# A change to a kernel

A Trainium2 kernel in Tile. Each change is traced through the code before it is run; then its result is given, and at the end why.

## The inputs

From the reference program:

~~~python
D_MODEL = 1024
BATCH = 1
SEQ = 1024
DEPTH = 2
DEC_BATCH = 8
DEC_SEQ = 8
PAST_LEN = 256
PAGE_SIZE = 128
N_A_LAYERS = DEPTH // 2
N_B_LAYERS = DEPTH - N_A_LAYERS
SSM_GROUP = 16
N_GROUPS = D_MODEL // SSM_GROUP
SSM_STATE = 64
SSM_CHUNK = 128
DT_MIN = 1e-3
DT_MAX = 1e-1
N_HEADS = 8
HEAD_DIM = 64
V_DIM = 2 * HEAD_DIM
QK_WIDTH = N_HEADS * 2 * HEAD_DIM
V_WIDTH = N_HEADS * V_DIM
D_FF = 2816
CONV_W = 3
Q_BLOCK = 128
NORM_EPS = 1e-6
kernel_name = 'yoco_s5_diffattn_convffn_step'
~~~

The reference program's inputs, by name, type and shape:

~~~text
x_prompt: float32 [1, 1024, 1024]
x_sample: float32 [8, 8, 1024]
state_ssm_re: float32 [1, 8, 64, 64]
state_ssm_im: float32 [1, 8, 64, 64]
state_conv: float32 [2, 8, 2, 5632]
cache_k: float32 [20, 128, 8, 128]
cache_v: float32 [20, 128, 8, 128]
page_table: int32 [8, 2]
a_pre_g: float32 [1, 1024]
a_post_g: float32 [1, 1024]
ssm_lam_re: float32 [1, 64, 64]
ssm_lam_im: float32 [1, 64, 64]
ssm_log_dt: float32 [1, 64]
ssm_b_re: float32 [1, 64, 64, 16]
ssm_b_im: float32 [1, 64, 64, 16]
ssm_c_re: float32 [1, 64, 16, 64]
ssm_c_im: float32 [1, 64, 16, 64]
ssm_d: float32 [1, 1024]
glu_w: float32 [1, 1024, 2048]
kv_norm_g: float32 [1024]
w_k: float32 [1024, 1024]
w_v: float32 [1024, 1024]
b_pre_g: float32 [1, 1024]
b_post_g: float32 [1, 1024]
w_q: float32 [1, 1024, 1024]
lam_q1: float32 [1, 64]
lam_k1: float32 [1, 64]
lam_q2: float32 [1, 64]
lam_k2: float32 [1, 64]
sub_g: float32 [1, 128]
w_o: float32 [1, 1024, 1024]
f_pre_g: float32 [2, 1024]
f_post_g: float32 [2, 1024]
w_up: float32 [2, 1024, 5632]
conv_w: float32 [2, 3, 5632]
conv_b: float32 [2, 5632]
w_down: float32 [2, 2816, 1024]
~~~

## The kernel

This version passes the check below. Parts that the changes do not touch are left out, as marked.

~~~python
import math
from contextlib import ExitStack
import concourse.bass as bass
import concourse.tile as tile
from concourse import mybir
from concourse.bass import ds, ts
from concourse.masks import make_identity
from concourse._compat import with_exitstack
F32 = mybir.dt.float32
BF16 = mybir.dt.bfloat16
F32R = mybir.dt.float32r
I32 = mybir.dt.int32
AF = mybir.ActivationFunctionType
ALU = mybir.AluOpType
AX = mybir.AxisListType
PSUM = bass.MemoryType.PSUM
DRAM = bass.MemoryType.DRAM
P = 128
D = 1024
KT = D // P
SEQ = 1024
NB = 8
NQ = 8
TS = NB * NQ
T = SEQ + TS
NTT = SEQ // P
G = 64
C = 16
S = 64
L = 8
NCH = SEQ // L
NU = NCH + NB
FF = 2816
F2 = 2 * FF
NF = FF // P
NH = 8
HD = 64
VD = 128
PAST = 256
EPS = 1e-6
LAM_INIT = 0.8 - 0.6 * math.exp(-0.3 * 1)
MAGIC = 12582912.0
RSQ_MAGIC = float(0x5F3759DF - (1 << 22) - (1 << 30))
TWO_PI = 6.283185
HALF_PI = 1.5707963
NSPL = ((0, 384), (384, 384), (768, 320))
def bc(ap, axis, n):
    a = ap.unsqueeze(axis)
    shp = list(a.shape)
    shp[axis] = n
    return a.broadcast_to(shp)
def consts():
    import numpy as np
    r = np.arange(P)
    h, j, q = r // 16, (r // 8) % 2, r % 8
    rows = np.stack([8.0 * 2.0 ** -(h + 1.0), q, j == 0, j == 1], axis=1).astype(np.float32)
    sel = ((h * NQ + q)[:, None] == np.arange(NH * NQ)[None, :]).astype(np.float32)
    return {"c_rows": rows, "c_sel": sel}
@with_exitstack
def trunk_kernel(ctx, tc, I, O):
    nc = tc.nc
    V = nc.vector
    A = nc.scalar
    PE = nc.tensor
    GP = nc.gpsimd
    uid = [0]
    def nm(s):
        uid[0] += 1
        return f"{s}_{uid[0]}"
    cpool = ctx.enter_context(tc.tile_pool(name="cpool", bufs=1))
    pspool = ctx.enter_context(tc.tile_pool(name="pspool", bufs=1, space=PSUM))
    dpool = ctx.enter_context(tc.tile_pool(name="dpool", bufs=1, space=DRAM))
    xpool = ctx.enter_context(tc.tile_pool(name="xpool", bufs=1, side="right"))
    def psum(tag="mm"):
        return pspool.tile([P, 512], F32, tag=tag, name=nm(tag), bufs=5 if tag == "mm" else 3)
    def psum_t():
        return psum("tr")
    def ctile(shape, tag, dtype=F32):
        return cpool.tile(shape, dtype, tag=tag, name=tag)
# ... lines 80 to 88 left out
    x1d = dpool.tile([T, D], F32, tag="x1d", name="x1d")
    def flat(t, n=512):
        return t[:, 0:n]
    def rstd_from(pool, ss, n, parts, tag, n_mean=D, bufs=None):
        kw = {"bufs": bufs} if bufs else {}
        v = pool.tile([P, n], F32, tag=tag + "v", name=nm("rv"), **kw)
        s = pool.tile([P, n], F32, tag=tag + "s", name=nm("rs"), **kw)
        r = pool.tile([P, n], F32, tag=tag + "r", name=nm("rr"), **kw)
        p = slice(0, parts)
        V.tensor_scalar(v[p], ss, -0.5 / n_mean, -0.5 * EPS, op0=ALU.mult, op1=ALU.add)
        V.tensor_scalar(r[p].bitcast(I32), v[p].bitcast(I32), -0.5, RSQ_MAGIC, op0=ALU.mult, op1=ALU.add)
        for _ in range(3):
            if n == 1:
                V.scalar_tensor_tensor(s[p], r[p], r[p], v[p], op0=ALU.mult, op1=ALU.mult)
            else:
                V.tensor_tensor(s[p], r[p], r[p], ALU.mult)
                V.tensor_tensor(s[p], s[p], v[p], ALU.mult)
            V.scalar_tensor_tensor(r[p], s[p], 1.5, r[p], op0=ALU.add, op1=ALU.mult)
        return r
    xh = xpool.tile([P, KT, T], F32R, tag="xT_hi", name="xT_hi")
    xl = xpool.tile([P, KT, T], F32R, tag="xT_lo", name="xT_lo")
    def split_evac(hi_ap, lo_ap, ps_ap, scale=None):
        if scale is None:
            A.copy(hi_ap, ps_ap)
            V.tensor_tensor(lo_ap, ps_ap, hi_ap.bitcast(F32), ALU.subtract)
        else:
            A.mul(hi_ap, ps_ap, scale)
            V.scalar_tensor_tensor(lo_ap, ps_ap, scale, hi_ap.bitcast(F32), op0=ALU.mult, op1=ALU.subtract)
    def pexp(pool, out, x, shape, tag):
        def pt(shp, t, dtype=F32):
            return pool.tile(shp, dtype, tag=t, name=nm(t))
# ... lines 120 to 125 left out
        V.tensor_scalar(n, xc, 1.4426950408889634, MAGIC, op0=ALU.mult, op1=ALU.add)
        V.tensor_scalar(n, n, MAGIC, None, op0=ALU.subtract)
# ... lines 128 to 132 left out
        V.tensor_scalar(p2, n, 127.0, 8388608.0, op0=ALU.add, op1=ALU.mult)
        V.scalar_tensor_tensor(out, q, 1.0, p2.bitcast(F32), op0=ALU.add, op1=ALU.mult)
    def s5():
        with ExitStack() as c5:
            small = c5.enter_context(tc.tile_pool(name="s5small", bufs=1, side="right"))
            keep = c5.enter_context(tc.tile_pool(name="s5keep", bufs=1))
            def kt_(shape, tag):
                return (keep if tag in ("Dt", "Yt") else small).tile(shape, F32, tag=tag, name=tag)
            xp = I["x_prompt"][0].rearrange("(k j) d -> k j d", j=L)
            xq = I["x_sample"]
            xsd = dpool.tile([TS, D], F32, tag="xsd", name="xsd")
            def smp(w):
                gw = P // NB * C
                return xsd[:, w * gw : (w + 1) * gw].rearrange("(b j) (g c) -> g b j c", j=L, c=C)
# ... lines 147 to 160 left out
            with tc.tile_pool(name="s5prep", bufs=1, reuse_waits="tile") as pr:
                def pt(shape, tag, dtype=F32):
                    return pr.tile(shape, dtype, tag=tag, name=tag)
# ... lines 164 to 235 left out
                R = pt([G, 10, S], "R")
# ... lines 237 to 266 left out
                NT = pt([G, 4, L, 2, S], "NT")
# ... lines 268 to 286 left out
                EX = pt([G, 4, 2, S], "EX")
# ... lines 288 to 293 left out
                for j in range(L):
                    xj = pr.tile([P, D], F32, tag="xj", name=nm("xj"), bufs=4)
# ... lines 296 to 342 left out
            bp = c5.enter_context(tc.tile_pool(name="s5blk", bufs=2, reuse_waits="tile"))
            up = c5.enter_context(tc.tile_pool(name="s5unit", bufs=2, reuse_waits="tile"))
            BG = 8
            NBK = G // BG
# ... lines 347 to 349 left out
            zs2 = bp.tile([2 * 32, L, P], F32, tag="zs", name="zs2", bufs=1)
            def bt_(tag, bufs=None):
                return bp.tile([P, BG, P], F32, tag=tag, name=nm(tag), **({"bufs": bufs} if bufs else {}))
            def angles(b):
                gs = slice(b * BG, (b + 1) * BG)
                cosT, sinT = bt_("cosT", 3), bt_("sinT", 3)
                GP.tensor_tensor(sinT, bc(Ex[:, 3, gs], 2, NCH), bc(kk, 1, BG), ALU.mult)
                V.tensor_scalar(cosT, sinT, MAGIC, None, op0=ALU.add)
                A.activation(cosT, cosT, AF.Identity, bias=mmagic)
                GP.tensor_tensor(sinT, cosT, sinT, ALU.subtract)
                A.activation(cosT, sinT, AF.Abs)
                A.activation(sinT, sinT, AF.Sin, scale=sgn2pi)
                A.activation(cosT, cosT, AF.Sin, bias=halfpi, scale=-TWO_PI)
                trig[b] = (cosT, sinT)
            def block_in(b):
                chs = slice(b * P, (b + 1) * P)
                xg = bt_("xg")
                zk = bp.tile([P, L, P], F32, tag="zk", name=nm("zk"), bufs=3)
                zs = zs2[32 * (b % 2) : 32 * (b % 2) + NB]
                nc.sync.dma_start(zk, xp[:, :, chs])
                for j in range(L):
                    A.mul(v4(xg)[:, :, j], zk[:, j].rearrange("p (g c) -> p g c", c=C), rs[:, j : j + 1])
                return xg, zk, zs
            def tables(b):
                gs = slice(b * BG, (b + 1) * BG)
                def tb(w):
                    return Dt[:, w, :, gs].rearrange("p j g -> p g j").unsqueeze(3).broadcast_to([P, BG, L, C])
                def yb(w):
                    return Yt[:, w, :, gs].rearrange("p c g -> p g c").unsqueeze(2).broadcast_to([P, BG, L, C])
                gn, cl, cw = bt_("gn"), bt_("cl"), bt_("cw")
# ... lines 380 to 399 left out
            def ut(tag, w=P, bufs=2):
                return up.tile([P, 3, w], F32, tag=tag, name=nm(tag), bufs=bufs)
            units = [(b, u0, min(3, BG - u0)) for b in range(NBK) for u0 in range(0, BG, 3)]
            live = {}
            def stage_t(k):
# ... lines 405 to 407 left out
                U = ut("U", NU, 3)
# ... lines 409 to 428 left out
            def stage_s(k):
# ... lines 430 to 445 left out
                E = ut("E")
# ... lines 447 to 499 left out
            def block(b):
                blocks[b] = block_in(b)
                yield
                yield from tables(b)
# ... lines 504 to 508 left out
            LA = 2
            AT = 0
            BST = (2, 2, 2, 2, 2, 2)
# ... lines 512 to 534 left out
            fs = up.tile([G, 2, S], F32, tag="fs", name="fs", bufs=1)
            ft = up.tile([G, 2, S], F32, tag="ft", name="ft", bufs=1)
# ... lines 537 to 552 left out
            gs_ = up.tile([P, 2, 4, S], F32, tag="gs_", name="gs_", bufs=1)
            gt_ = up.tile([P, 2, 4, S], F32, tag="gt_", name="gt_", bufs=1)
            lre = bc(l4[:, 0], 1, 4)
            lim = bc(l4[:, 1], 1, 4)
            V.tensor_tensor(gs_[:, 0], pv[:, :, 0], lre, ALU.mult)
            V.tensor_tensor(gt_[:, 0], pv[:, :, 1], lim, ALU.mult)
# ... lines 559 to 564 left out
    wstack = ExitStack()
    pools = {}
    ORDER = [NTT] + list(range(NTT))
    ORDER_U = [0, 3, 1, 4, 2, 5, 6, NTT, 7]
    def open_dense():
        pools["w"] = wstack.enter_context(tc.tile_pool(name="wpool", bufs=1, reuse_waits="tile"))
        pools["ph"] = wstack.enter_context(tc.tile_pool(name="phase", bufs=1, reuse_waits="tile"))
    def close_dense():
        wstack.close()
        pools.clear()
    NWX = 11
    def wslot(name, dtype=F32):
        c = pools["wc"] = (pools.get("wc", -1) + 1) % NWX
        return pools["w"].tile([P, 1024], dtype, tag=f"wx{c}", name=nm(name), bufs=1)
    def load_w(parts, gains=None):
        wp = pools["w"]
        raw = wp.tile([P, 1024], F32, tag="raw", name=nm("raw"), bufs=2)
        hi, lo = wslot("whi", F32R), wslot("wlo", F32R)
        for view, src in parts:
# ... lines 584 to 591 left out
    NACC, NGR = 14, 5
    def slot(tag, shape=None, dtype=F32):
        al = {"gx": "acc", "post": "acc", "junk": "gr"}
        shp, bufs = {"acc": ([P, 2 + SEQ + NB * 10], NACC), "gx": ([P, 4, 2 * P], NACC), "gr": ([P, 512], NGR),
                     "xr": ([P, D], 2), "junk": ([P, D], NGR), "post": ([P, D], NACC),
                     "cvo": ([P, 4, 18], 2), "cpar": ([P, 2 * NF, 20], 1), "ss": ([P, 1], 4)}[tag]
        tag = al.get(tag, tag)
        return pools["ph"].tile(shape or shp, dtype, tag=tag, name=nm(tag), bufs=bufs)
    def mm3(out, lh, ll, rh, rl, start, stop, skip=False):
        kw = {"skip_group_check": True} if skip else {}
        PE.matmul(out, lh, rh, start=start, stop=False, **kw)
        PE.matmul(out, lh, rl, start=False, stop=False, **kw)
        PE.matmul(out, ll, rh, start=False, stop=stop, **kw)
    def tokens(tt):
        return (tt * P, P) if tt < NTT else (SEQ, TS)
    def row_bcast(src):
        t = slot("post")
        nc.sync.dma_start(t, src.partition_broadcast(P))
        return t
    def col_gain(src, tag):
        t = pools["ph"].tile([P, KT], F32, tag=tag, name=tag, bufs=1)
        nc.sync.dma_start(t, src.rearrange("(kt p) -> p kt", p=P))
        return t
    def square_sum(y, n):
        junk = slot("junk", dtype=BF16)
        ss = slot("ss")
        A.activation(junk[0:n], y, AF.Square, accum_out=ss[0:n])
        return ss[0:n]
    def rms_rstd(t, n):
        return rstd_from(pools["ph"], square_sum(t, n), 1, n, "n1", bufs=4)
    def tail_a(y, tt, post, xsrc, xdst, last=False):
        t0, n = tokens(tt)
        xr = slot("xr")
        nc.sync.dma_start(xr[0:n], xsrc(tt))
        halves = (slice(512, D), slice(0, 512)) if last else (slice(0, D),)
        ss = square_sum(y, n)
        for hs in halves:
            (V if last else GP).tensor_tensor(y[:, hs], y[:, hs], post[0:n, hs], ALU.mult)
        r = rstd_from(pools["ph"], ss, 1, n, "n1", bufs=4)
        for hs in halves:
            V.scalar_tensor_tensor(y[:, hs], y[:, hs], r[0:n], xr[0:n, hs], op0=ALU.mult, op1=ALU.add)
            nc.sync.dma_start(xdst(tt)[:, hs], y[:, hs])
    def tail_n(y, tt):
        n = tokens(tt)[1]
        r = rms_rstd(y, n)
        A.mul(y, y, r[0:n])
    def transposed(y, n):
        ps = psum_t()
        for c in range(4):
            PE.transpose(ps[:, c * n : (c + 1) * n], y[:, c * P : (c + 1) * P], ident[0:n, 0:n])
        return ps[:, 0 : 4 * n].rearrange("p (c t) -> p c t", c=4)
    def tail_b(y, tt, scale=None):
        t0, n = tokens(tt)
        for h in range(2):
            split_evac(xh[:, 4 * h : 4 * h + 4, t0 : t0 + n], xl[:, 4 * h : 4 * h + 4, t0 : t0 + n],
                       transposed(y[:, 512 * h : 512 * h + 512], n), scale)
    HT = 384
    class Combos:
        def __init__(self):
            self.tiles = [slot("acc", [P, 3, HT], F32R) for _ in range(8)]
        def view(self, s, part, kt, n=1):
            t, a = divmod(4 * s + kt, 3)
            return self.tiles[4 * part + t][:, a : a + n]
        def rhs(self, s, kt):
            return [self.view(s, part, kt)[:, 0] for part in range(2)]
        def store(self, s, t, c0):
            k = 0
            while k < 4:
                n = min(3 - (4 * s + k) % 3, 4 - k)
                hi, lo = [self.view(s, part, k, n)[:, :, c0 : c0 + P] for part in range(2)]
                split_evac(hi, lo, t[:, k : k + n])
                k += n
        def pair(self, ya, yb, tt):
            t0 = tt * P
            tr = lambda y: transposed(y, P)
            t1, t2, t3, t4 = [slot("gr") for _ in range(4)]
            a, b = slice(0, 512), slice(512, D)
            V.tensor_tensor(t1, yb[:, a], ya[:, a], ALU.subtract)
            GP.tensor_tensor(t3, yb[:, b], yb[:, a], ALU.subtract)
            GP.tensor_tensor(t2, yb[:, b], t1, ALU.subtract)
            V.tensor_tensor(t4, ya[:, b], t2, ALU.subtract)
            split_evac(xh[:, 0:4, t0 : t0 + P], xl[:, 0:4, t0 : t0 + P], tr(t1))
            split_evac(xh[:, 4:8, t0 : t0 + P], xl[:, 4:8, t0 : t0 + P], tr(yb[:, b]))
            for s, t in enumerate((t2, t3, t4)):
                self.store(s, tr(t), t0 - HT)
    class Tail:
        def __init__(self):
            self.n, self.q, self.combos = [], [], None
        def add(self, y, tt, *a):
            tail_a(y, tt, *a)
            self.norm()
            self.n.append((y, tt))
            if len(self.q) > 2:
                self.pop()
        def norm(self):
            for a in self.n:
                tail_n(*a)
            self.q += self.n
            self.n = []
        def pop(self):
            if self.q:
                y, tt = self.q.pop(0)
                if self.combos and HT <= tt * P < 2 * HT:
                    self.combos.pair(self.first, y, tt)
                else:
                    tail_b(y, tt)
                    self.first = y
    tail = Tail()
    def x_in(tt):
        t0, n = tokens(tt)
        return I["x_prompt"][0, t0 : t0 + n] if tt < NTT else I["x_sample"].rearrange("b q d -> (b q) d")
    def x_out(tt):
        t0, n = tokens(tt)
        return O["y_prompt"][0, t0 : t0 + n] if tt < NTT else O["y_sample"].rearrange("b q d -> (b q) d")
    def x_scr(buf):
        def f(tt):
            t0, n = tokens(tt)
            return buf[t0 : t0 + n]
        return f
    def sample_pair(t=None):
        t = slot("gx", [P, KT, 2 * TS], F32R) if t is None else t
        A.copy(t[:, :, 0:TS], xh[:, :, SEQ:T].bitcast(F32))
        V.tensor_copy(t[:, :, TS : 2 * TS], xl[:, :, SEQ:T].bitcast(F32))
        return t
    def tok_mm(tt, units, xsx):
        t0, n = tokens(tt)
        ps = psum()
        for kt in range(KT):
            wh, wl = (u[:, kt % 2] for u in units[kt // 2])
            if n == P:
                mm3(ps, xh[:, kt, t0 : t0 + n], xl[:, kt, t0 : t0 + n], wh, wl, kt == 0, kt == KT - 1)
            else:
                PE.matmul(ps, xsx[:, kt], wh, start=kt == 0, stop=False)
                PE.matmul(ps, xsx[:, kt], wl, start=False, stop=kt == KT - 1)
        return ps
    def half_units(wsrc, half, gains=lambda k2: None):
        wv = wsrc.rearrange("(kt p) f -> p kt f", p=P)
        u3 = lambda t: t.rearrange("p (k f) -> p k f", f=512)
        hs = slice(half * 512, half * 512 + 512)
        units = []
        for k2 in range(KT // 2):
            hi, lo = load_w([(u3, wv[:, 2 * k2 : 2 * k2 + 2, hs])], gains(k2))
            units.append((u3(hi), u3(lo)))
        return units
    def fold_sample(dst, ps, t=None):
        t = slot("gr") if t is None else t
        A.copy(t[0:TS], ps[TS : 2 * TS])
        V.tensor_tensor(dst, ps[0:TS], t[0:TS], ALU.add)
    def glu():
        wv = I["glu_w"][0].rearrange("(kt p) f -> p kt f", p=P)
        u4 = lambda t: t.rearrange("p (k s f) -> p k s f", k=2, s=2)
        u3 = lambda t: t.rearrange("p (k f) -> p k f", k=2)
        def units(q):
            us = []
            for k2 in range(KT // 2):
                hi, lo = load_w([(lambda r, s=s: u4(r)[:, :, s],
                                  wv[:, 2 * k2 : 2 * k2 + 2, s * D + q * 256 : s * D + (q + 1) * 256])
                                 for s in range(2)])
                us.append((u3(hi), u3(lo)))
            return us
        ws = units(0)
        xsx = sample_pair()
        post = row_bcast(I["a_post_g"][0])
        ao = {}
        for q in range(4):
            if q:
                ws = units(q)
            qs_ = slice(q * 256, (q + 1) * 256)
            for tt in ORDER_U:
                n = tokens(tt)[1]
                if q == 0:
                    ao[tt] = slot("acc")
                ps = tok_mm(tt, ws, xsx)
                if n < P:
                    g = slot("gr")[0:n]
                    fold_sample(g, ps)
                else:
                    g = ps
                sg = slot("gr")
                A.activation(sg[0:n, 0:256], g[:, 256:512], AF.Sigmoid)
                V.tensor_tensor(ao[tt][0:n, qs_], g[:, 0:256], sg[0:n, 0:256], ALU.mult)
                if q == 3:
                    if tt == 0:
                        tail.combos = Combos()
                    y = ao[tt][0:n, 0:D]
                    tail.add(y, tt, post, x_in, x_scr(x1d))
            if q == 0:
                conv_params(0)
        tail.norm()
    NPAR = 20
    NCV = 18
    LORD = (NTT, 0, 2, 4, 6)
    def conv_params(i):
        cpar = slot("cpar")
        pools["cpar"] = cpar
        for q in range(6):
            fq = min(8, 2 * NF - 8 * q)
            fs = slice(q * 8 * P, (q * 8 + fq) * P)
            rows = slot("xr")
            nc.sync.dma_start(rows[0:3, 0 : fq * P], I["conv_w"][i, :, fs])
            nc.sync.dma_start(rows[3:4, 0 : fq * P], I["conv_b"][i : i + 1, fs])
            nc.sync.dma_start(rows[4:NPAR, 0 : fq * P],
                                I["state_conv"][i].rearrange("b r f -> (b r) f")[:, fs])
            ps = psum_t()
            for f in range(fq):
                PE.transpose(ps[:, f * NPAR : (f + 1) * NPAR], rows[0:NPAR, f * P : (f + 1) * P],
                             ident[0:NPAR, 0:NPAR])
            V.tensor_copy(cpar[:, q * 8 : q * 8 + fq], ps[:, 0 : fq * NPAR].rearrange("p (f r) -> p f r", r=NPAR))
    def ffn_up(i, fpg, down):
        cp = pools["cpar"]
        wv = I["w_up"][i].rearrange("(kt p) f -> p kt f", p=P)
        u3 = lambda t: t.rearrange("p (k f) -> p k f", f=P)
        st, cvos = {}, {}
        cb = tail.combos
        def inputs(f):
            raws, hbs = [], []
            for s in range(2):
                raw = pools["w"].tile([P, 1024], F32, tag="raw", name=nm("raw"), bufs=2)
                rv = u3(raw)
                nc.sync.dma_start(rv, wv[:, :, s * FF + f * P : s * FF + (f + 1) * P])
                GP.tensor_tensor(rv, rv, bc(fpg, 2, P), ALU.mult)
                raws.append(rv)
            a11, a12, a21, a22 = [r[:, 4 * k : 4 * k + 4] for r in raws for k in range(2)]
            s12, s34 = u3(slot("xr")), u3(slot("xr"))
            s1, s2, s3, s4 = [t[:, 4 * k : 4 * k + 4] for t in (s12, s34) for k in range(2)]
            GP.tensor_tensor(s1, a21, a22, ALU.add)
            GP.tensor_tensor(s2, s1, a11, ALU.subtract)
            GP.tensor_tensor(s3, a11, a21, ALU.subtract)
            GP.tensor_tensor(s4, a12, s2, ALU.subtract)
            ws = []
            for r in (raws[0], s12, s34, raws[1]):
                hi, lo = u3(wslot("whi", F32R)), u3(wslot("wlo", F32R))
                split_evac(hi, lo, r)
                ws.append((hi, lo))
            for s in range(2):
                hb = slot("acc")
                hs = hb[:, 2 + SEQ :].rearrange("p (b r) -> p b r", r=10)
                GP.memset(hb[:, 0:2], 0.0)
                GP.tensor_copy(hs[:, :, 0:2], cp[:, s * NF + f, 4:NPAR].rearrange("p (b r) -> p b r", r=2))
                hbs.append(hb)
            st[f] = ws, hbs, []
        def prod(ps, w, k0, rhs, start):
            for k in range(4):
                rh, rl = rhs(k)
                mm3(ps[:, 0:HT], w[0][:, k0 + k], w[1][:, k0 + k], rh, rl, start and k == 0, k == 3, True)
        def x(k0, t0):
            return lambda k: (xh[:, k0 + k, t0 : t0 + HT], xl[:, k0 + k, t0 : t0 + HT])
        NAHEAD = 1
# ... lines 840 to 866 left out
        def rest(f, s):
            ws, hbs, _ = st[f]
            hi, lo = ws[3 * s]
            hb = hbs[s]
            n0, wd = 2 * HT, T - 2 * HT
            hs = hb[:, 2 + SEQ :].rearrange("p (b r) -> p b r", r=10)
            ps = psum()
            for kt in range(KT):
                mm3(ps[:, 0:wd], hi[:, kt], lo[:, kt], xh[:, kt, n0:T], xl[:, kt, n0:T], kt == 0, kt == KT - 1)
            wp = SEQ - n0
            A.copy(hb[:, 2 + n0 : 2 + SEQ], ps[:, 0:wp])
            A.copy(hs[:, :, 2:10], ps[:, wp:wd].rearrange("p (b q) -> p b q", q=NQ))
        def conv(f, s):
            _, hbs, hcs = st[f]
            if s == 0 and f % 2 == 0:
                cvos[f] = slot("cvo")
            cvo = cvos[f - f % 2]
            ft = s * NF + f
            hb = hbs[s]
            hs = hb[:, 2 + SEQ :].rearrange("p (b r) -> p b r", r=10)
            hc = slot("acc")[:, 0:T]
            hcv = hc[:, SEQ:T].rearrange("p (b q) -> p b q", q=NQ)
            A.activation(hc[:, 0:SEQ], hb[:, 2 : 2 + SEQ], AF.Identity, bias=cp[:, ft, 3:4],
                         scale=cp[:, ft, 2:3])
            A.activation(hcv, hs[:, :, 2:10], AF.Identity, bias=cp[:, ft, 3:4], scale=cp[:, ft, 2:3])
            for tap in (1, 0):
                wt = cp[:, ft, tap : tap + 1]
                V.scalar_tensor_tensor(hc[:, 0:SEQ], hb[:, tap : tap + SEQ], wt, hc[:, 0:SEQ],
                                       op0=ALU.mult, op1=ALU.add)
                V.scalar_tensor_tensor(hcv, hs[:, :, tap : tap + NQ], wt, hcv, op0=ALU.mult, op1=ALU.add)
            co = cvo[:, 2 * s + f % 2]
            GP.tensor_copy(co[:, 0:2], hb[:, SEQ : SEQ + 2])
            GP.tensor_copy(co[:, 2:NCV].rearrange("p (b r) -> p b r", r=2), hs[:, :, 8:10])
            if s == 0:
                A.activation(hc, hc, AF.Gelu_apprx_tanh)
            hcs.append(hc)
        def outputs(f):
            hcs = st.pop(f)[2]
            V.tensor_tensor(hcs[1], hcs[0], hcs[1], ALU.mult)
            nc.sync.dma_start(gd[f], hcs[1])
            if f % 2 == 1:
                cvo = cvos.pop(f - 1)
                ps = psum_t()
                for j in range(4):
                    PE.transpose(ps[0:NCV, j * P : (j + 1) * P], cvo[:, j], ident)
                cr = slot("gr")
                A.copy(cr[0:NCV], ps[0:NCV])
                crv = cr.rearrange("r (s f) -> r s f", s=2)
                fs = slice((f - 1) * P, (f + 1) * P)
                nc.sync.dma_start(O["conv_prompt"][i, 0].rearrange("r (s f) -> r s f", s=2)[:, :, fs], crv[0:2])
                nc.sync.dma_start(O["conv_sample"][i].rearrange("b r (s f) -> (b r) s f", s=2)[:, :, fs],
                                    crv[2:NCV])
# ... lines 919 to 937 left out
        tail.combos = None
    class Down:
        WOP = ("b11", "t1", "t2", "b21", "b22", "t3", "t4")
        AOP = {"b11": 0, "b21": 1, "t4": 2, "t1": 3, "t2": 4, "t3": 5, "b22": 6}
        def __init__(self, i):
            self.wv = I["w_down"][i].rearrange("(f p) d -> p f d", p=P)
            last = i == 0
            self.plan = [("p", 0, 2)] + [("s", f, 4) for f in (2, 6, 10, 14)] + [("p" if last else "s", 18, 4)]
            self.steps = []
            for c, (kind, f0, nf) in enumerate(self.plan):
                self.steps += [(c, tt) for tt in (ORDER if kind == "p" else LORD if c == len(self.plan) - 1 else (0, 2, 4, NTT, 6))]
            self.gx, self.ws, self.loads = {}, {}, {}
            fh, fl = [t.rearrange("p k t -> p (k t)") for t in (xh, xl)]
            self.xq = [fh[:, 1024 * j : 1024 * j + 1024] for j in range(7)]
            self.xp = [fl[:, 1024 * j : 1024 * j + 1024] for j in range(3)]
            cut = lambda t, o, n: t[:, o : o + n]
            self.pc = [cut(fl, 3072 + 896 * j, 896) for j in range(6)] + [cut(fh, 7168, 896)]
            self.first = self.pc[1], self.pc[2], self.pc[0]
            self.np, self.staged = 2, 0
        def weights(self, c):
# ... lines 958 to 965 left out
            for e in range(2):
                raw = [pools["w"].tile([P, 1024], F32, tag="raw", name=nm("raw"), bufs=2) for _ in range(2)]
# ... lines 968 to 987 left out
        def load(self, c, n=99):
            if c < len(self.plan):
                if c not in self.loads:
                    self.loads[c] = self.weights(c)
                for _ in range(n):
                    if next(self.loads[c], 0) == 0:
                        break
        def piece(self):
            self.np = (self.np + 1) % 10
            return self.pc[self.np] if self.np < 7 else slot("acc", dtype=F32R)[:, 0:896]
        def upto(self, k):
            while self.staged <= min(k, len(self.steps) - 1):
                self.stage(self.staged)
                self.staged += 1
        def stage(self, k):
            c, tt = self.steps[k]
            kind, f0, nf = self.plan[c]
            t0, n = tokens(tt)
            if kind == "p" or tt == NTT:
                if k == 1:
                    gr = self.gr0[:, P : 3 * P].rearrange("p (f t) -> p f t", f=2)
                else:
                    self.gr0 = gr = slot("xr" if k in (2, 3) else "gr")
                    gr = gr[:, 0 : nf * n].rearrange("p (f t) -> p f t", f=nf)
                if c:
                    gx = slot("gx", dtype=F32R)
                elif k < 2:
                    gx = slot("gr", [P, 2, 2 * P], F32R)
                else:
                    gx = self.first[(k + 1) % 3][:, 0 : 4 * P].rearrange("p (f t) -> p f t", f=2)
                nc.sync.dma_start(gr, gd[f0 : f0 + nf, :, t0 : t0 + n].rearrange("f p t -> p f t"))
                split_evac(gx[:, 0:nf, 0:n], gx[:, 0:nf, n : 2 * n], gr)
                self.gx[k] = gx
                return
            self.gx[k] = []
            for e in range(2):
                gr = slot("gr", [P, 2, 2 * P])
                nc.sync.dma_start(gr, gd[f0 + 2 * e : f0 + 2 * e + 2, :, t0 : t0 + 2 * P].rearrange("f p t -> p f t"))
                hi, lo = [self.piece().rearrange("p (o t) -> p o t", t=P) for _ in range(2)]
                sr = slot("gr").rearrange("p (o t) -> p o t", t=P)
                a11, a21, a12, a22 = [gr[:, f, P * h : P * h + P] for f in range(2) for h in range(2)]
                s1, s2, s3, s4 = [sr[:, o] for o in range(4)]
                GP.tensor_tensor(s1, a21, a22, ALU.add)
                GP.tensor_tensor(s2, s1, a11, ALU.subtract)
                GP.tensor_tensor(s3, a11, a21, ALU.subtract)
                GP.tensor_tensor(s4, a12, s2, ALU.subtract)
                split_evac(hi[:, 0:2], lo[:, 0:2], gr[:, :, 0:P])
# ... lines 1035 to 1037 left out
        def begin(self):
            self.load(0)
            self.upto(1)
    def ffn_down(dn, i, xsrc, xdst, norm):
        acc = {}
        post = [None]
        nch = len(dn.plan)
        def done(tt):
            n = tokens(tt)[1]
            y = acc[tt][0:n, 0:D]
            if n < P:
                u = slot("xr")
                A.copy(u[0:n], acc[tt][n : 2 * n, 0:D])
                V.tensor_tensor(y, y, u[0:n], ALU.add)
            if norm:
                tail.add(y, tt, post[0], xsrc, xdst)
            else:
                tail_a(y, tt, post[0], xsrc, xdst, tt == NTT - 1)
# ... lines 1056 to 1079 left out
        def add(tt, h, ps):
            a = acc[tt][:, h * 512 : (h + 1) * 512]
            V.tensor_tensor(a, ps, a, ALU.add)
        def sample(k, c):
            gx, ws = dn.gx.pop(k), dn.ws[c]
            def prod(ps, o, w, start):
                for e in range(2):
                    for j in range(2):
                        PE.matmul(ps, gx[:, 2 * e + o, 0 : 2 * TS], ws[e, w][j], start=start and e + j == 0,
                                  stop=e + j == 2, skip_group_check=True)
# ... lines 1090 to 1099 left out
            def prod(ps, w, start):
                for e in range(2):
                    (ah, al), (wh, wl) = gx[e], ws[e, w]
                    o = dn.AOP[w]
                    mm3(ps, ah[:, o], al[:, o], wh, wl, start and e == 0, e == 1, True)
# ... lines 1105 to 1129 left out
        def flush():
            while rest:
                g, cn = rest.pop()
                next(g)
                dn.load(cn, 1)
        def finish():
            while ends:
                done(ends.pop(0))
        for k, (c, tt) in enumerate(dn.steps):
# ... lines 1139 to 1174 left out
    def lam_column(lp):
        for t, src in ((kvgc, I["kv_norm_g"]), (bpgc, I["b_pre_g"][0])):
            g = slot("gr")
            nc.sync.dma_start(g[:, 0:KT], src.rearrange("(kt p) -> p kt", p=P))
            A.copy(t, g[:, 0:KT])
        pr_ = lp.tile([P, 2], F32, tag="lpr", name="lpr")
        for k in range(2):
            t = slot("gr")
            a, b = t[:, 0:HD], t[:, HD : 2 * HD]
            nc.sync.dma_start(a, I[f"lam_q{k + 1}"][0].partition_broadcast(P))
            nc.sync.dma_start(b, I[f"lam_k{k + 1}"][0].partition_broadcast(P))
            V.tensor_tensor(a, a, b, ALU.mult)
            V.tensor_reduce(pr_[:, k : k + 1], a, AX.X, ALU.add)
        e = lp.tile([P, 2], F32, tag="le", name="le")
        pexp(lp, e, pr_, [P, 2], "lx")
        V.tensor_tensor(nlam, e[:, 1:2], e[:, 0:1], ALU.subtract)
        V.tensor_scalar(nlam, nlam, -LAM_INIT, None, op0=ALU.add)
        g = slot("gr")
        nc.sync.dma_start(g[:, 0:1], I["sub_g"][0].rearrange("(e o) -> e o", o=1))
        V.tensor_scalar(sgc, g[:, 0:1], 1.0 - LAM_INIT, None, op0=ALU.mult)
    NK = PAST + NQ
    class Samples:
        def __init__(self, pool):
            self.pool = pool
            t = self.t = lambda shape, tag, bufs=1: pool.tile(shape, F32, tag=tag, name=nm(tag), bufs=bufs)
            cst = t([P, 4], "cst")
            GP.dma_start(cst, I["c_rows"])
            cut = lambda w, *ns: [w[:, sum(ns[:i]) : sum(ns[: i + 1])] for i in range(len(ns))]
            bs, s0, s1, self.sel, self.sq, c0 = cut(slot("acc"), NK, NK, NK, NH * NQ, VD, TS)
            c1, *obs = cut(slot("acc"), TS, *[2 * VD] * 4)
            self.sts, self.cbs = (s0, s1), (c0, c1)
            self.obs = [o.rearrange("p (g e) -> p g e", e=VD) for o in obs]
            GP.dma_start(self.sel, I["c_sel"])
            mk = s1
            GP.iota(bs, pattern=[[1, NK]], base=-PAST, channel_multiplier=0, allow_small_or_imprecise_dtypes=True)
            V.tensor_scalar(bs, bs, cst[:, 1:2], None, op0=ALU.subtract)
            V.tensor_scalar(mk, bs, 0.0, -1e32, op0=ALU.is_gt, op1=ALU.mult)
            V.scalar_tensor_tensor(bs, bs, cst[:, 0:1], mk, op0=ALU.mult, op1=ALU.add)
            rc = t([P, 1], "rc")
            V.scalar_tensor_tensor(rc, cst[:, 3:4], nlam, cst[:, 2:3], op0=ALU.mult, op1=ALU.add)
            self.bs, self.rc = bs, rc
            self.pgt = pool.tile([1, NB * 2], I32, tag="pgt", name="pgt", bufs=1)
            GP.dma_start(self.pgt, I["page_table"].rearrange("b n -> (b n)").rearrange("(o x) -> o x", o=1))
            self.kT, self.st, self.w = {}, {}, {}
# ... lines 1219 to 1233 left out
        def new_keys(self):
            ks = slot("acc")[0:TS, 0:D]
            nc.sync.dma_start(ks, kd[SEQ:T])
            self.ksT = slot("cpar", [P, NH, TS])
            ps = psum_t()
            for h in range(NH):
                PE.transpose(ps[:, h * TS : (h + 1) * TS], ks[:, h * P : (h + 1) * P], ident[0:TS, 0:TS])
            V.tensor_copy(self.ksT, ps.rearrange("p (h t) -> p h t", t=TS))
        def page(self, cache, b, n):
            t = slot("acc")
            pg = nc.sync.value_load(self.pgt[0:1, 2 * b + n : 2 * b + n + 1], min_val=0,
                                    max_val=I["cache_k"].shape[0] - 1)
            nc.sync.dma_start(t[:, 0:D], I[cache][ds(pg, 1)].rearrange("o p h e -> (o p) (h e)"))
            return t
# ... lines 1248 to 1278 left out
        def weights(self, b):
            st, cb = self.st.pop(b)
            ps = psum_t()
            for n in range(3):
                w = min(P, NK - n * P)
                PE.matmul(ps[0:w, n * TS : (n + 1) * TS], st[:, n * P : n * P + w], cb, start=True, stop=True)
            if b % 4 == 0:
                self.wt = slot("xr", [P, 4, 3, TS])
            wt = self.wt[:, b % 4]
            A.copy(wt[:, 0:2], ps[:, 0 : 2 * TS].rearrange("p (n t) -> p n t", t=TS))
            A.copy(wt[0:NQ, 2], ps[0:NQ, 2 * TS : 3 * TS])
            self.w[b] = wt
# ... lines 1291 to 1314 left out
    def kv_proj(sa):
# ... lines 1316 to 1325 left out
        def q_steps():
            for half in range(2):
                ps = psum()
                for k2 in range(KT // 2):
                    raw = pools["w"].tile([P, 1024], F32, tag="raw", name=nm("raw"), bufs=2)
# ... lines 1331 to 1378 left out
    def attention():
        with ExitStack() as ca:
            ap1 = ca.enter_context(tc.tile_pool(name="att1", bufs=1, reuse_waits="tile"))
            ap = ca.enter_context(tc.tile_pool(name="att", bufs=1, reuse_waits="tile"))
            def at(shape, tag, bufs=1, dtype=F32, pool=None):
                return (pool or ap).tile(shape, dtype, tag=tag, name=nm(tag), bufs=bufs)
            wq = I["w_q"][0].rearrange("(kt p) f -> p kt f", p=P)
            heads = {}
            QY = (1, 3, 5)
            def bias(h):
                tb = at([P, SEQ], "tb", 2, pool=ap1)
                if h == 0:
                    GP.iota(tb, pattern=[[4, SEQ]], base=-4 * (SEQ - P), channel_multiplier=-4,
                            allow_small_or_imprecise_dtypes=True)
                    GP.affine_select(tb[:, SEQ - P :], tb[:, SEQ - P :], pattern=[[-1, P]], compare_op=ALU.is_ge,
                                     fill=-1e32, base=0, channel_multiplier=1)
                else:
                    GP.tensor_scalar(tb, heads[h - 1]["tb"], 0.5, None, op0=ALU.mult)
                return tb
            def values_in(h):
                v = heads[h]["v"] = at([P, NTT, VD], f"v{h % 2}")
                (nc.sync if h else GP).dma_start(v, vd[0:SEQ, h * P : (h + 1) * P].rearrange("(n p) e -> p n e", p=P))
            def prep(h):
                hc = slice(h * P, (h + 1) * P)
                H = heads[h] = {}
# ... lines 1404 to 1447 left out
            def row_in(tt):
                t0, n = tokens(tt)
                e = D if tt == NTT else D - 2 * P
                rows[tt] = at([P, D], ("kr", "row")[tt % 2])
                nc.sync.dma_start(rows[tt][0:n, 0:e], od[t0 : t0 + n, 0:e])
            def row_T(tt):
                t = rows.pop(tt)
                if tt < NTT:
                    for h in (NH - 2, NH - 1):
                        A.copy(t[:, h * P : (h + 1) * P], heads[h]["oh"][:, tt])
                tail_b(t[0 : tokens(tt)[1]], tt, sgc)
            us = []
            def o_weights(k2):
                wv = I["w_o"][0].rearrange("(kt p) f -> p kt f", p=P)
                tags = (("qwh", "qwl"), ("kh00", "kh10"), ("kl00", "kl10"), ("qx00", "qx10"))[k2]
                raw = at([P, 2, 512], "qraw")
                hi, lo = [at([P, 2, 512], t, 1, F32R) for t in tags]
                nc.sync.dma_start(raw, wv[:, 2 * k2 : 2 * k2 + 2, 0:512])
                A.copy(hi, raw)
                (GP if k2 < OWG else V).tensor_tensor(lo, raw, hi.bitcast(F32), ALU.subtract)
                us.append((hi, lo))
            def o_half(tt, us, xsx):
                t0, n = tokens(tt)
                ps = tok_mm(tt, us, xsx)
                o = at([P, 512], "oo", 2)
                if n == P:
                    A.copy(o, ps)
                else:
                    fold_sample(o[0:n], ps, at([P, 512], "oo", 2))
                (GP if tt in OL else nc.scalar).dma_start(yod[t0 : t0 + n], o[0:n])
            def stage_a(h, i):
                H = heads[h]
# ... lines 1480 to 1482 left out
                S_ = [at([P, SEQ], f"S{j}", 4) for j in range(2)]
# ... lines 1484 to 1499 left out
            def stage_b(h, i, S_, sl, mid=None):
                H = heads[h]
# ... lines 1502 to 1535 left out
            LA = 3
            OL = (0,)
            OWG = 4
            OWN = (-3, -2, -1, 0)
            STEPS = [0, 1, 1, 2, 2, 3, 3, 4, 4, 4]
            steps = {}
            QORD = [0, 1, 2, 3, 4, 5, 6, 7]
            items = [(h, QORD[i] if h < NH - 1 else NTT - 1 - i) for h in range(NH) for i in range(NTT)]
            live = {}
            for n in range(-LA, len(items)):
# ... lines 1546 to 1572 left out
                else:
                    def mid():
                        if i == NTT - 2:
                            o_half(NTT, us, sample_pair(at([P, KT, 2 * TS], "v0", 1, F32R)))
                        else:
                            o_half(i + 2, us, None)
# ... lines 1579 to 1585 left out
    def o_proj():
        ws = half_units(I["w_o"][0], 1)
        post = row_bcast(I["b_post_g"][0])
        conv_params(1)
        xsx = sample_pair()
        for tt in ORDER_U:
            if tt == 0:
                tail.combos = Combos()
            t0, n = tokens(tt)
            y = slot("acc")
            nc.sync.dma_start(y[0:n, 0:512], yod[t0 : t0 + n])
            ps = tok_mm(tt, ws, xsx)
            if n == P:
                A.copy(y[:, 512:D], ps)
            else:
                fold_sample(y[0:n, 512:D], ps)
            tail.add(y[0:n, 0:D], tt, post, x_scr(x2d), x_scr(x3d))
        tail.norm()
    dtile = lambda name, shape: dpool.tile(shape, F32, tag=name, name=name)
    x2d = dtile("x2d", [T, D])
    gd = dtile("gd", [NF, P, T])
    x3d = dtile("x3d", [T, D])
    kd = dtile("kd", [T, D])
    vd = dtile("vd", [T, D])
    od = dtile("od", [T, D])
    yod = dtile("yod", [T, 512])
    kvgc = ctile([P, KT], "kvg")
    bpgc = ctile([P, KT], "bpg")
    nlam = ctile([P, 1], "nlam")
    sgc = ctile([P, 1], "sgc")
    s5()
    open_dense()
    lam_column(cpool)
    glu()
    down = Down(0)
    ffn_up(0, col_gain(I["f_pre_g"][0], "fg"), down)
    ffn_down(down, 0, x_scr(x1d), x_scr(x2d), True)
    with tc.tile_pool(name="satt", bufs=1, reuse_waits="tile") as sp:
        kv_proj(Samples(sp))
    close_dense()
    attention()
    open_dense()
    o_proj()
    down = Down(1)
    ffn_up(1, col_gain(I["f_pre_g"][1], "fg"), down)
    ffn_down(down, 1, x_scr(x3d), x_out, False)
    close_dense()
_INS = ["x_prompt", "x_sample", "state_ssm_re", "state_ssm_im", "state_conv", "cache_k", "cache_v", "page_table",
        "a_pre_g", "a_post_g", "ssm_lam_re", "ssm_lam_im", "ssm_log_dt", "ssm_b_re", "ssm_b_im", "ssm_c_re",
        "ssm_c_im", "ssm_d", "glu_w", "kv_norm_g", "w_k", "w_v", "b_pre_g", "b_post_g", "w_q", "lam_q1", "lam_k1",
        "lam_q2", "lam_k2", "sub_g", "w_o", "f_pre_g", "f_post_g", "w_up", "conv_w", "conv_b", "w_down"]
_OUTS = [("y_prompt", (1, SEQ, D)), ("y_sample", (NB, NQ, D)), ("ssm_re_prompt", (1, 1, G, S)),
         ("ssm_im_prompt", (1, 1, G, S)), ("conv_prompt", (2, 1, 2, F2)), ("k_prompt", (1, SEQ, NH, VD)),
         ("v_prompt", (1, SEQ, NH, VD)), ("ssm_re_sample", (1, NB, G, S)), ("ssm_im_sample", (1, NB, G, S)),
         ("conv_sample", (2, NB, 2, F2)), ("k_sample", (NB, NQ, NH, VD)), ("v_sample", (NB, NQ, NH, VD))]
def kernel(**inputs):
    import numpy as np
# ... lines 1643 to 1645 left out
    arrays, I, O = {}, {}, {}
    for name, a in [(n, inputs[n]) for n in _INS] + list(consts().items()):
        a = np.ascontiguousarray(a)
        arrays[f"in_{name}_dram"] = a
        I[name] = nc.dram_tensor(f"in_{name}_dram", a.shape, mybir.dt.from_np(a.dtype), kind="ExternalInput").ap()
    for name, shape in _OUTS:
        O[name] = nc.dram_tensor(f"out_{name}_dram", shape, F32, kind="ExternalOutput").ap()
# ... lines 1653 to 1657 left out
~~~

## The check

Each version is built for the chip and then run in the instruction-level simulator with its race detector on. The run must end, and the outputs must be finite and agree with the reference within bounds. A version can fail by a data race, a semaphore race, a deadlock, NaN or inf, wrong values, a read of memory that it has not written, or a refusal by the build. The simulator fills memory that was never written with NaN and refuses most reads of bytes that still belong to an earlier tile. Tile gives a tile its slot at its first write; tiles of one tag take their slots in the order in which the code first writes them, while other ready work may be reordered; a deadlock over slots is found when the kernel is built.

## Change 1, to the kernel above

~~~diff
--- before.py
+++ after.py
@@ -43,7 +43,7 @@
 RSQ_MAGIC = float(0x5F3759DF - (1 << 22) - (1 << 30))
 TWO_PI = 6.283185
 HALF_PI = 1.5707963
-NSPL = ((0, 384), (384, 384), (768, 320))
+TG = SEQ + 10 * NB
 def bc(ap, axis, n):
     a = ap.unsqueeze(axis)
     shp = list(a.shape)
@@ -566,6 +566,7 @@
     pools = {}
     ORDER = [NTT] + list(range(NTT))
     ORDER_U = [0, 3, 1, 4, 2, 5, 6, NTT, 7]
+    ORDER_O = [NTT, 0, 3, 1, 4, 2, 5, 6, 7]
     def open_dense():
         pools["w"] = wstack.enter_context(tc.tile_pool(name="wpool", bufs=1, reuse_waits="tile"))
         pools["ph"] = wstack.enter_context(tc.tile_pool(name="phase", bufs=1, reuse_waits="tile"))
@@ -608,10 +609,6 @@
         t = slot("post")
         nc.sync.dma_start(t, src.partition_broadcast(P))
         return t
-    def col_gain(src, tag):
-        t = pools["ph"].tile([P, KT], F32, tag=tag, name=tag, bufs=1)
-        nc.sync.dma_start(t, src.rearrange("(kt p) -> p kt", p=P))
-        return t
     def square_sum(y, n):
         junk = slot("junk", dtype=BF16)
         ss = slot("ss")
@@ -626,15 +623,18 @@
         halves = (slice(512, D), slice(0, 512)) if last else (slice(0, D),)
         ss = square_sum(y, n)
         for hs in halves:
-            (V if last else GP).tensor_tensor(y[:, hs], y[:, hs], post[0:n, hs], ALU.mult)
+            V.tensor_tensor(y[:, hs], y[:, hs], post[0:n, hs], ALU.mult)
         r = rstd_from(pools["ph"], ss, 1, n, "n1", bufs=4)
         for hs in halves:
             V.scalar_tensor_tensor(y[:, hs], y[:, hs], r[0:n], xr[0:n, hs], op0=ALU.mult, op1=ALU.add)
             nc.sync.dma_start(xdst(tt)[:, hs], y[:, hs])
-    def tail_n(y, tt):
+    def tail_n(y, tt, gain=None):
         n = tokens(tt)[1]
         r = rms_rstd(y, n)
-        A.mul(y, y, r[0:n])
+        if gain is None:
+            A.mul(y, y, r[0:n])
+        else:
+            V.scalar_tensor_tensor(y, y, r[0:n], gain[0:n], op0=ALU.mult, op1=ALU.mult)
     def transposed(y, n):
         ps = psum_t()
         for c in range(4):
@@ -667,8 +667,8 @@
             t1, t2, t3, t4 = [slot("gr") for _ in range(4)]
             a, b = slice(0, 512), slice(512, D)
             V.tensor_tensor(t1, yb[:, a], ya[:, a], ALU.subtract)
-            GP.tensor_tensor(t3, yb[:, b], yb[:, a], ALU.subtract)
-            GP.tensor_tensor(t2, yb[:, b], t1, ALU.subtract)
+            V.tensor_tensor(t3, yb[:, b], yb[:, a], ALU.subtract)
+            V.tensor_tensor(t2, yb[:, b], t1, ALU.subtract)
             V.tensor_tensor(t4, ya[:, b], t2, ALU.subtract)
             split_evac(xh[:, 0:4, t0 : t0 + P], xl[:, 0:4, t0 : t0 + P], tr(t1))
             split_evac(xh[:, 4:8, t0 : t0 + P], xl[:, 4:8, t0 : t0 + P], tr(yb[:, b]))
@@ -676,16 +676,16 @@
                 self.store(s, tr(t), t0 - HT)
     class Tail:
         def __init__(self):
-            self.n, self.q, self.combos = [], [], None
+            self.n, self.q, self.combos, self.gain, self.lag = [], [], None, None, 2
         def add(self, y, tt, *a):
             tail_a(y, tt, *a)
             self.norm()
             self.n.append((y, tt))
-            if len(self.q) > 2:
+            if len(self.q) > self.lag:
                 self.pop()
         def norm(self):
             for a in self.n:
-                tail_n(*a)
+                tail_n(*a, self.gain)
             self.q += self.n
             self.n = []
         def pop(self):
@@ -752,6 +752,7 @@
         ws = units(0)
         xsx = sample_pair()
         post = row_bcast(I["a_post_g"][0])
+        tail.gain = row_bcast(I["f_pre_g"][0])
         ao = {}
         for q in range(4):
             if q:
@@ -797,8 +798,9 @@
                 PE.transpose(ps[:, f * NPAR : (f + 1) * NPAR], rows[0:NPAR, f * P : (f + 1) * P],
                              ident[0:NPAR, 0:NPAR])
             V.tensor_copy(cpar[:, q * 8 : q * 8 + fq], ps[:, 0 : fq * NPAR].rearrange("p (f r) -> p f r", r=NPAR))
-    def ffn_up(i, fpg, down):
+    def ffn_up(i, down):
         cp = pools["cpar"]
+        tail.gain = None
         wv = I["w_up"][i].rearrange("(kt p) f -> p kt f", p=P)
         u3 = lambda t: t.rearrange("p (k f) -> p k f", f=P)
         st, cvos = {}, {}
@@ -809,15 +811,14 @@
                 raw = pools["w"].tile([P, 1024], F32, tag="raw", name=nm("raw"), bufs=2)
                 rv = u3(raw)
                 nc.sync.dma_start(rv, wv[:, :, s * FF + f * P : s * FF + (f + 1) * P])
-                GP.tensor_tensor(rv, rv, bc(fpg, 2, P), ALU.mult)
                 raws.append(rv)
             a11, a12, a21, a22 = [r[:, 4 * k : 4 * k + 4] for r in raws for k in range(2)]
             s12, s34 = u3(slot("xr")), u3(slot("xr"))
             s1, s2, s3, s4 = [t[:, 4 * k : 4 * k + 4] for t in (s12, s34) for k in range(2)]
-            GP.tensor_tensor(s1, a21, a22, ALU.add)
-            GP.tensor_tensor(s2, s1, a11, ALU.subtract)
-            GP.tensor_tensor(s3, a11, a21, ALU.subtract)
-            GP.tensor_tensor(s4, a12, s2, ALU.subtract)
+            V.tensor_tensor(s1, a21, a22, ALU.add)
+            V.tensor_tensor(s2, s1, a11, ALU.subtract)
+            V.tensor_tensor(s3, a11, a21, ALU.subtract)
+            V.tensor_tensor(s4, a12, s2, ALU.subtract)
             ws = []
             for r in (raws[0], s12, s34, raws[1]):
                 hi, lo = u3(wslot("whi", F32R)), u3(wslot("wlo", F32R))
@@ -884,16 +885,11 @@
             ft = s * NF + f
             hb = hbs[s]
             hs = hb[:, 2 + SEQ :].rearrange("p (b r) -> p b r", r=10)
-            hc = slot("acc")[:, 0:T]
-            hcv = hc[:, SEQ:T].rearrange("p (b q) -> p b q", q=NQ)
-            A.activation(hc[:, 0:SEQ], hb[:, 2 : 2 + SEQ], AF.Identity, bias=cp[:, ft, 3:4],
-                         scale=cp[:, ft, 2:3])
-            A.activation(hcv, hs[:, :, 2:10], AF.Identity, bias=cp[:, ft, 3:4], scale=cp[:, ft, 2:3])
+            hc = slot("acc")[:, 0:TG]
+            A.activation(hc, hb[:, 2 : 2 + TG], AF.Identity, bias=cp[:, ft, 3:4], scale=cp[:, ft, 2:3])
             for tap in (1, 0):
-                wt = cp[:, ft, tap : tap + 1]
-                V.scalar_tensor_tensor(hc[:, 0:SEQ], hb[:, tap : tap + SEQ], wt, hc[:, 0:SEQ],
+                V.scalar_tensor_tensor(hc, hb[:, tap : tap + TG], cp[:, ft, tap : tap + 1], hc,
                                        op0=ALU.mult, op1=ALU.add)
-                V.scalar_tensor_tensor(hcv, hs[:, :, tap : tap + NQ], wt, hcv, op0=ALU.mult, op1=ALU.add)
             co = cvo[:, 2 * s + f % 2]
             GP.tensor_copy(co[:, 0:2], hb[:, SEQ : SEQ + 2])
             GP.tensor_copy(co[:, 2:NCV].rearrange("p (b r) -> p b r", r=2), hs[:, :, 8:10])
@@ -903,7 +899,7 @@
         def outputs(f):
             hcs = st.pop(f)[2]
             V.tensor_tensor(hcs[1], hcs[0], hcs[1], ALU.mult)
-            nc.sync.dma_start(gd[f], hcs[1])
+            nc.sync.dma_start(gd[f, :, 0:TG], hcs[1])
             if f % 2 == 1:
                 cvo = cvos.pop(f - 1)
                 ps = psum_t()
@@ -1004,19 +1000,27 @@
             kind, f0, nf = self.plan[c]
             t0, n = tokens(tt)
             if kind == "p" or tt == NTT:
+                w = n if tt < NTT else 10 * NB
                 if k == 1:
-                    gr = self.gr0[:, P : 3 * P].rearrange("p (f t) -> p f t", f=2)
+                    gr = self.gr0[:, 2 * P : 4 * P].rearrange("p (f t) -> p f t", f=2)
                 else:
                     self.gr0 = gr = slot("xr" if k in (2, 3) else "gr")
-                    gr = gr[:, 0 : nf * n].rearrange("p (f t) -> p f t", f=nf)
+                    gr = gr[:, 0 : nf * w].rearrange("p (f t) -> p f t", f=nf)
                 if c:
                     gx = slot("gx", dtype=F32R)
                 elif k < 2:
                     gx = slot("gr", [P, 2, 2 * P], F32R)
                 else:
                     gx = self.first[(k + 1) % 3][:, 0 : 4 * P].rearrange("p (f t) -> p f t", f=2)
-                nc.sync.dma_start(gr, gd[f0 : f0 + nf, :, t0 : t0 + n].rearrange("f p t -> p f t"))
-                split_evac(gx[:, 0:nf, 0:n], gx[:, 0:nf, n : 2 * n], gr)
+                if tt < NTT:
+                    nc.sync.dma_start(gr, gd[f0 : f0 + nf, :, t0 : t0 + n].rearrange("f p t -> p f t"))
+                    split_evac(gx[:, 0:nf, 0:n], gx[:, 0:nf, n : 2 * n], gr)
+                else:
+                    e = TG - 2 - SEQ
+                    nc.sync.dma_start(gr[:, :, 0:e], gd[f0 : f0 + nf, :, SEQ + 2 : TG].rearrange("f p t -> p f t"))
+                    q4 = lambda a, r: a.rearrange("p f (b q) -> p f b q", q=r)
+                    split_evac(q4(gx[:, 0:nf, 0:n], NQ), q4(gx[:, 0:nf, n : 2 * n], NQ),
+                               q4(gr, 10)[:, :, :, 0:NQ])
                 self.gx[k] = gx
                 return
             self.gx[k] = []
@@ -1586,9 +1590,10 @@
     def o_proj():
         ws = half_units(I["w_o"][0], 1)
         post = row_bcast(I["b_post_g"][0])
+        tail.gain, tail.lag = row_bcast(I["f_pre_g"][1]), 1
         conv_params(1)
         xsx = sample_pair()
-        for tt in ORDER_U:
+        for tt in ORDER_O:
             if tt == 0:
                 tail.combos = Combos()
             t0, n = tokens(tt)
@@ -1603,7 +1608,7 @@
         tail.norm()
     dtile = lambda name, shape: dpool.tile(shape, F32, tag=name, name=name)
     x2d = dtile("x2d", [T, D])
-    gd = dtile("gd", [NF, P, T])
+    gd = dtile("gd", [NF, P, TG])
     x3d = dtile("x3d", [T, D])
     kd = dtile("kd", [T, D])
     vd = dtile("vd", [T, D])
@@ -1618,7 +1623,7 @@
     lam_column(cpool)
     glu()
     down = Down(0)
-    ffn_up(0, col_gain(I["f_pre_g"][0], "fg"), down)
+    ffn_up(0, down)
     ffn_down(down, 0, x_scr(x1d), x_scr(x2d), True)
     with tc.tile_pool(name="satt", bufs=1, reuse_waits="tile") as sp:
         kv_proj(Samples(sp))
@@ -1627,7 +1632,7 @@
     open_dense()
     o_proj()
     down = Down(1)
-    ffn_up(1, col_gain(I["f_pre_g"][1], "fg"), down)
+    ffn_up(1, down)
     ffn_down(down, 1, x_scr(x3d), x_out, False)
     close_dense()
 _INS = ["x_prompt", "x_sample", "state_ssm_re", "state_ssm_im", "state_conv", "cache_k", "cache_v", "page_table",
~~~

### Trace

1. The hunks in order.
- `NSPL` goes; `TG = SEQ + 10 * NB` = 1104 comes.
- `ORDER_O` puts the sample tile 8 first.
- `col_gain` goes, with tag "fg".
- `tail_a`: the `post` multiply moves from GpSimd to VectorE.
- `tail_n` takes `gain`; with it, one `scalar_tensor_tensor` replaces `A.mul`.
- `Combos.pair`: `t2`, `t3` move to VectorE.
- `Tail` gets `gain` and `lag`.
- `glu`: one more "post" tile (tag "acc", 14 slots).
- `ffn_up`: `fpg` and its multiply go, `tail.gain = None`, `s1..s4` move to VectorE.
- `conv`: `hc` is 1104 wide and computed in one piece from `hb`.
- `outputs`: stores `gd[f, :, 0:TG]`.
- `Down.stage`: new sample layout in `gr`, new offset into `gr0`.
- `o_proj`: one more "acc" tile, `lag` 1, `ORDER_O`.
- `gd` becomes [22, 128, 1104]; the two `ffn_up` calls lose an argument.

2. Removed names. No printed line uses `NSPL`, and both printed `col_gain` calls are gone. Lines 840 to 866 and 919 to 937 of `ffn_up` are left out.

3. Bounds in `conv`. The "acc" shape is `2 + SEQ + NB * 10` = 1106 columns. The activation reads `hb[:, 2 : 2 + TG]` = 2..1105, tap 1 reads 1..1104, tap 0 reads 0..1103. All lie inside the tile.

4. Who writes those columns of `hb`? `GP.memset(hb[:, 0:2], 0.0)` writes 0..1. `hs` covers 1026..1105 as 8 rows of 10: `GP.tensor_copy(hs[:, :, 0:2], ...)` writes r = 0, 1 and `A.copy(hs[:, :, 2:10], ...)` writes r = 2..9. Columns 770..1025 come from `A.copy(hb[:, 2 + n0 : 2 + SEQ], ...)`. Columns 2..769 are written in left-out lines and are read no differently than before. The new reads, 1026..1105, all have printed writers, and `hc` is written whole by the activation before the taps read it.

5. Layout of the samples in `hc`. Now hc[c] = w2·hb[c+2] + w1·hb[c+1] + w0·hb[c] + b. The old sample value for (b, q) was w2·hs[b, q+2] + w1·hs[b, q+1] + w0·hs[b, q], and hs[b, r] = hb[1026 + 10b + r]. So c = 1026 + 10b + q: b = 0 gives 1026..1033, b = 4 gives 1066..1073, b = 7 gives 1096..1103, the last column below 1104. Columns 1024, 1025, 1034, 1035 and so on mix neighbouring rows; they are finite, pass through Gelu and the product, and go to `gd`.

6. Reading them back. `e = TG - 2 - SEQ` = 78, source `SEQ + 2 : TG` = 1026..1103, 78 columns. In `gr`, index 10b + q holds sample (b, q). `q4(gr, 10)[:, :, :, 0:NQ]` selects q = 0..7, largest index 77, so columns 78 and 79 of each f, never written, are outside the selected elements. The mixed columns are skipped too. `gx[:, 0:nf, 0:64]` viewed with q = 8 matches the shape [128, nf, 8, 8], three free dims, for `A.copy` and `V.tensor_tensor`; whether the builder takes such a view is not printed.

7. Sizes in `stage`. `steps` begins with `ORDER`: k = 0 is tile 8, nf = 2, w = 80, columns 0..159 of a 512-wide "gr". k = 1 is tile 0 and uses `gr0[:, 256:512]`; the old offset 128 would have met 128..159, the new one is disjoint. For nf = 4 the sample tile needs 320 columns, a prompt tile 512; both fit. The DMA runs are 312 bytes, contiguous in the last dim.

8. The gain, in arithmetic. Before, row d of `w_up` was scaled by g[d]; now column d of the normalised y is. The product sum over d is the same, and the Strassen combinations in `pair` and `inputs` are linear in y and in the raw weights. In1 `gain[0:n]` is [n, 1024] like `y`, both start at partition 0, and so does the pointer `r[0:n]`, which meets the Trainium skill's VectorE page rule on two SBUF inputs starting in one quadrant.

9. Does every tile get the gain exactly when it should? `glu` ends with `tail.norm()`, which empties `self.n` with the gain set; only `self.q` entries, already normalised, remain. `ffn_up` then clears the gain, so the norm in `ffn_down(down, 0, ..., True)` takes `A.mul`. `o_proj` sets it again and also ends with `tail.norm()`. The row DMA writes all 128 × 1024 values before any read, ordered by Tile.

10. Removed waits. The dropped `GP.tensor_tensor(rv, ...)` stood between the DMA and the readers of `rv`; those readers now depend on the DMA directly through Tile's tracking. The moved VectorE operands all start at partition 0.

11. Pop order in `o_proj`. `pop` is first in, first out: 8, 0, 3, 1, 4, 2, 5, 6, 7. Tiles 3, 4, 5 satisfy 384 ≤ tt·128 < 768 and pair with `self.first` = 0, 1, 2, each popped just before. `Combos()` is made at tt == 0, after tile 8's add, where `q` is still empty.

12. Can a pop overwrite `xh` before `tok_mm` reads it? A pop of tile X writes only X's columns, after `tok_mm(X)`; `pair` writes the columns of tt. With lag 1: add(8) leaves q empty, add(0) q = [8], add(3) pops 8, add(1) pops 0, add(4) pops 3, and so on to add(7), which pops 5. `norm` leaves q = [6, 7]. Samples were copied to `xsx` earlier. The old order left three entries; `pop` tests `if self.q`, so a spare pop in `ffn_up` does nothing. `lag` stays 1 afterwards, but `ffn_down` 1 has `norm` False.

13. "acc" slots in `o_proj`: `post`, gain, `xsx` and 8 combos make 11 of 14, leaving 3 for y. y8, y0, y3 take them. y1 needs y8 freed by pop(8), traced at add(3). y4 needs y0, last read by `pair` at pop(3), which is traced after y4's DMA. Does that close a cycle? `pair` needs tail_n(3), traced at add(1), and four of five "gr" slots. Inside add(4), `tail_a` first writes a "junk" tile (tag "gr") that waits on y4, and same-tag first writes keep code order, so `t1..t4` come behind it. The chain is y4 → free slot → `pair(0, 3)` → junk(4) → y4. Live at that point: y0, y3, y1. y1 is released only at `pair(1, 4)`, y3 at `pair(0, 3)`. Combos tiles are first written in `store`, after y1 and y4 in code order, so they hold no slot yet: 3 + y0, y3, y1, y4 = 7. The cycle does not form.

14. Correcting the count by first writes. At pair(0, 3), `store` touches views 4s + k = 0..11, all 4 tiles per part, so 8 slots: 3 + 8 + y0, y3, y1, y4 = 15. But `pair` reads y0 only in `t1` and `t4`, which need no combos slot, so y0 frees first; y3 frees after its transposes. Then 14 at most. y2 needs a slot: y3's. add(2) pops 1. y5: live y1, y4, y2, plus 11 = 14. y1 is released by pair(1, 4), popped at add(5)? Recount: add(4) pops 3 only if pops run 8 at add(3), 0 at add(1), 3 at add(4), 1 at add(2), 4 at add(5). So pair(1, 4) is traced inside add(5), behind junk(5), which waits on y5. `xsx` is last read by `tok_mm(8)`, first in `ORDER_O`, so it is long free: 10 + y1, y4, y2, y5 = 14. It fits.

15. "acc" slots in `glu`: `xsx`, `post`, gain and 9 `ao` = 12, lag 2. Pops: 0 at add(4), 3 at add(2). The combos need 8 slots at pair(0, 3), with 2 free plus ao0 and ao3: 4. Further slots come from ao1, ao4 only through pair(1, 4), whose `t2` needs "gr" slots. Before the change 5 were available, also short of 8, so a count short of 8 can resolve. Store order is tiles hi0, lo0, hi1, lo1 (s = 0), then tile 2 pairs at s = 1, tile 3 at s = 2. `tr(t)` moves t2, t3, t4 into the 3 "tr" banks, freeing "gr", while stores stall. Then pair(1, 4) computes `t1..t4` on VectorE and frees ao1. Its transposes need a "tr" bank: store 0 completes with 4 slots and frees one. Store 1 needs 2 more: ao1, then ao4 after `tr(t1)`, `tr(yb[:, b])` cycle through the free bank. Store 2 needs 2 more: `xsx` after `tok_mm(8)`, ao2 via pair(2, 5). pair(1, 4) parks t2, t3 in two banks, t4 in "gr"; pair(2, 5) needs four "gr" in order, `t1..t4`, and four are free. ao2 frees. Feasible, narrowly, if VectorE work may pass the stalled stores.

16. Weighing. Layout, bounds and gain placement should hold. The riskiest new read is `q4(gr, 10)[:, :, :, 0:NQ]`, closed by `gr[:, :, 0:e]` covering index 77. The extra "acc" tile in `glu` leaves little margin, so a slot deadlock at build is the main rival. A pass is the likelier outcome.

Verdict before the run: it passes the check (chance of passing: 57 in 100).

### Result

The version passed the check. It also gave the right result on a Trainium2 chip.

## Why change 1 passed

A near version deadlocked:

~~~text
DeadlockException: Deadlock detected!
Tile raw_3349_18773 (needed by I-18774, InstDMACopy from kernel.py::813) is waiting for a slot of tag 'raw' of pool 'wpool' (bufs=2); all of that tag's slots are held by raw_3314_18500, raw_3315_18502.
Tile acc_3272_18298 (needed by I-18299, InstDMACopy from kernel.py::1601) is waiting for a slot of tag 'acc' of pool 'phase' (bufs=14); all of that tag's slots are held by acc_3146_17698, acc_3147_17700, acc_3171_17827, acc_3172_17828, acc_3173_17829, acc_3174_17830, acc_3175_17831, acc_3176_17832, acc_3177_17833, acc_3178_17834, acc_3205_17959, acc_3220_18035, acc_3235_18111, acc_3257_18222.
[cut]
~~~

From that version to this one:

~~~diff
--- before.py
+++ after.py
@@ -677,10 +677,10 @@
     class Tail:
         def __init__(self):
-            self.n, self.q, self.combos, self.gain = [], [], None, None
+            self.n, self.q, self.combos, self.gain, self.lag = [], [], None, None, 2
         def add(self, y, tt, *a):
             tail_a(y, tt, *a)
             self.norm()
             self.n.append((y, tt))
-            if len(self.q) > 2:
+            if len(self.q) > self.lag:
                 self.pop()
         def norm(self):
@@ -1591,5 +1591,5 @@
         ws = half_units(I["w_o"][0], 1)
         post = row_bcast(I["b_post_g"][0])
-        tail.gain = row_bcast(I["f_pre_g"][1])
+        tail.gain, tail.lag = row_bcast(I["f_pre_g"][1]), 1
         conv_params(1)
         xsx = sample_pair()
~~~

The place that decides is tag "acc" (`NACC` = 14) in `o_proj`, which gained the `tail.gain` tile. The rule is the one stated under "The check", not one from a skill page: tiles of one tag take slots in code order, so a `y` that can get a slot only from a `pair` inside its own `tail.add`, whose "gr" tiles come after the junk tile that needs this `y`, waits for ever.

With `len(self.q) > 2`, `pair(0, 3)` falls in add(2) and `pair(1, 4)` in add(6). The DMA into y6 finds `post`, gain, 8 combos, y1, y4, y2 and y5: 14. y1 and y4 go only in `pair(1, 4)`, whose "gr" tiles come after the junk tile that needs y6.

The message does not name the tiles, but the numbering fits: acc_3146 and acc_3147 are likely `post` and gain, acc_3171 to acc_3178 the combos, acc_3205, acc_3220, acc_3235, acc_3257 the four `y`, and acc_3272 y6. The 'raw' wait in `ffn_up` is likely a consequence.

`tail.gain, tail.lag = ..., 1` moves `pair(1, 4)` into add(5). The count reaches 14 three times and never passes it: 10 + y0, y3, y1, y4 at most in `pair(0, 3)`, 10 + y1, y4, y2, y5 at y5, and 10 + y2, y5, y6, y7 at y7.

The earlier kernel ran with lag 2 but had no gain tile: `post`, 8 combos and five `y` make 14, `xsx` likely being freed by `tok_mm`, which needs no "acc" slot.

The trace in hindsight. Step 14 decided it: "10 + y1, y4, y2, y5 = 14". It left out the equal peak at y7.

Step 13, "leaving 3 for y", is false, and with it "y1 needs y8 freed" and "y4 needs y0": the combos hold no slot at those writes, as that step itself says further on. Once the combos are written 4 are left, since `xsx` is freed after the first `tok_mm`. Step 14's "= 15" is 14 for the same reason, as its end concedes. Step 15, "parks t2, t3 in two banks", is false: those stores write tiles 0 to 2, which already hold slots; only `t4` waits.

The run settles the `glu` slot count and the builder's acceptance of the `q4` views. Steps 2, 4 and 12 rested on left-out lines of `ffn_up`; step 15 guessed at scheduling. Step 16 named `glu` as the rival; the near version deadlocked in `o_proj`.

To carry over. When a change adds a long-lived tile to a shared pool tag or alters how late a queue releases its tiles, count that tag's live tiles at each first write in code order. Check that the instruction which frees the needed slot does not depend on the tile waiting for it.
